# Hybrid attention and gated-linear-attention layer with top-4 mixture of experts

A Trainium2 kernel in raw Bass, and a series of changes to it. Each change is traced through the code, then its result is given.

The kernel normalises 256 tokens, projects them, runs softmax attention beside a chunked gated linear attention, adds the mixed result to the residual in `acc`, and then routes every token to four of 32 experts. Each engine has its own instruction stream, and named semaphores carry every dependency between streams, with `step` ordering dependent instructions on the vector engine. Expert weights stream in chunks of 2048 values per partition through the 16 slots of `ring`, with four `extra` buffers for chunks 12 to 15 of the first pass; `ring_full` announces a chunk and `chunks_used` frees its slot. One iteration handles two pairs of experts: the tensor engine packs the chosen tokens, multiplies up into banks 0 to 3 and down into banks 6 and 7, and spreads the gated result into banks 4 to 7, from which the vector engine adds it to `acc`.

## The inputs

The reference program's inputs, by name, type and shape:

~~~text
x: float32 [1, 256, 1024]
norm1_g: float32 [1, 1024]
w_in: float32 [1, 1024, 3088]
gla_gate_up: float32 [1, 16, 256]
gla_gate_bias: float32 [1, 256]
gla_norm_g: float32 [1, 128]
q_norm_g: float32 [1, 64]
k_norm_g: float32 [1, 64]
rel_bias: float32 [1, 8, 513]
w_out: float32 [1, 1024, 1024]
norm2_g: float32 [1, 1024]
router_w: float32 [1, 1024, 32]
router_b: float32 [1, 32]
moe_w_in: float32 [1, 32, 1024, 2048]
moe_b_in: float32 [1, 32, 2048]
moe_w_out: float32 [1, 32, 1024, 1024]
moe_b_out: float32 [1, 32, 1024]
~~~

## The kernel

This version passes the check below. Parts that the changes do not touch are left out, as marked.

~~~python
from contextlib import ExitStack
import concourse.bass as bass
from concourse import mybir
P = 128
D = 1024
S = 256
T = S // P
CHUNK = 64
NCH = S // CHUNK
KD = D // P
EPS = 1e-6
GH, GDK, GDV, GRANK, GTAU = 4, 64, 128, 16, 16.0
AH, ADH = 8, 64
REL_CLIP = 256
MASK_VALUE = -1e30
NE, TOPK, F = 32, 4, 1024
ALPHA, LIMIT = 1.702, 7.0
GROUP = 512
UNITS = 4
SPLITS = 3
AQ, AK, AV, GQK, GV, OG = range(6)
GROUP_COL = (1552, 2064, 2576, 0, 512, 1040)
LR_COL = 1024
SLOTS = 64
ROUNDS = S // SLOTS
PAIRS = 2
EPI = 2 * PAIRS
ITERS = NE // EPI
CHUNK_F = 2048
RING = 16
JOB_CHUNKS = 2 * KD + KD
ITER_CHUNKS = PAIRS * JOB_CHUNKS
EXTRA = 4
FIRST_EXTRA = RING - EXTRA
# ... lines 35 to 39 left out
ALU = mybir.AluOpType
ACT = mybir.ActivationFunctionType
AX = mybir.AxisListType.X
def build(nc, x, norm1_g, w_in, gla_gate_up, gla_gate_bias, gla_norm_g, q_norm_g, k_norm_g,
          rel_bias, w_out, norm2_g, router_w, router_b, moe_w_in, moe_b_in, moe_w_out,
          moe_b_out, out):
    with ExitStack() as ctx:
        def sb(name, shape, dt=F32):
            return ctx.enter_context(nc.sbuf_tensor(name, shape, dt))
        def sem(name):
            return ctx.enter_context(nc.semaphore(name))
        with nc.sbuf_tensor("split_parts", [P, 5 * CHUNK_F], F32R) as split_parts:
# ... lines 52 to 79 left out
        def part(base, off, *dims):
            n = 1
            for d in dims:
                n *= d
            v = base[:, off:off + n]
            if len(dims) == 1:
                return v
            names = "abc"[:len(dims)]
            return v.rearrange("p (%s) -> p %s" % (" ".join(names), " ".join(names)),
                               **{c: d for c, d in zip(names, dims)})
        def split_part(off, *dims):
            return part(parts, off, *dims)
# ... lines 92 to 145 left out
        bank = [ctx.enter_context(nc.psum_tensor(f"bank{i}", [P, 512], F32)) for i in range(8)]
# ... lines 147 to 155 left out
        result_ready = sem("result_ready")
        pool_step, ident_ready, consts_ready, bias_split = map(sem, ("pool_step", "ident_ready", "consts_ready", "bias_split"))
        vec_step, act_step = sem("vec_step"), sem("act_step")
        sq1, root1, rstd1 = map(sem, ("sq1", "root1", "rstd1"))
        router_scaled, low_rank_ready = map(sem, ("router_scaled", "low_rank_ready"))
        params_turned, gains_ready = map(sem, ("params_turned", "gains_ready"))
        hT_psum, hT_written, hT_high_ready, hT_low_ready = map(
            sem, ("hT_psum", "hT_written", "hT_high_ready", "hT_low_ready"))
        w_high_ready, w_low_ready, units_used = map(sem, ("w_high_ready", "w_low_ready", "units_used"))
        proj_ready = sem("proj_ready")
        lr_psum, lrT_psum, lr_ready, z_psum, abs_z, log_ready = map(sem, ("lr_psum", "lrT_psum", "lr_ready", "z_psum", "abs_z", "log_ready"))
        qk_squared, qk_summed, qk_root, qk_normed = map(sem, ("qk_squared", "qk_summed", "qk_root", "qk_normed"))
        qkT_psum, qkT_ready = map(sem, ("qkT_psum", "qkT_ready"))
        score_psum, score_ready, max_ready, exp_ready, prob_ready = map(
            sem, ("score_psum", "score_ready", "max_ready", "exp_ready", "prob_ready"))
        glaq_psum, glaq_ready = map(sem, ("glaq_psum", "glaq_ready"))
        rev_psum, rev_exp, kdec_ready = map(sem, ("rev_psum", "rev_exp", "kdec_ready"))
        probT_psum, probT_ready = map(sem, ("probT_psum", "probT_ready"))
        u_psum, state_ready = map(sem, ("u_psum", "state_ready"))
        att_psum, att_ready = map(sem, ("att_psum", "att_ready"))
        gate_sig, gla_psum, gla_squared, gla_summed, gla_root, gla_normed = map(
            sem, ("gate_sig", "gla_psum", "gla_squared", "gla_summed", "gla_root", "gla_normed"))
        glaT_psum, glaT_ready = map(sem, ("glaT_psum", "glaT_ready"))
        mix_psum, x1_ready = map(sem, ("mix_psum", "x1_ready"))
        sq2, root2, rstd2 = map(sem, ("sq2", "root2", "rstd2"))
        part0_ready, rest_ready, part1_ready, h2_ready = map(
            sem, ("part0_ready", "rest_ready", "part1_ready", "h2_ready"))
        x1T_psum, x1T_act, x1T_dve, logit_psum, top_ready, top_expd = map(
            sem, ("x1T_psum", "x1T_act", "x1T_dve", "logit_psum", "top_ready", "top_expd"))
        mask_ready, rank_psum, slots_ready, flags_ready = map(
            sem, ("mask_ready", "rank_psum", "slots_ready", "flags_ready"))
        gated_ready, bias_pick_ready = map(sem, ("gated_ready", "bias_pick_ready"))
        chunks_used, route_ready, pack_psum, pack_ready, hidden_psum = map(
            sem, ("chunks_used", "route_ready", "pack_psum", "pack_ready", "hidden_psum"))
        glu_clipped, lin_clipped, sig_ready, glu_ready, hidden_ready = map(
            sem, ("glu_clipped", "lin_clipped", "sig_ready", "glu_ready", "hidden_ready"))
        hiddenT_psum, hiddenT_ready, gatherT_psum, gatherT_ready = map(
            sem, ("hiddenT_psum", "hiddenT_ready", "gatherT_psum", "gatherT_ready"))
        y_psum, y_ready, comb_psum, comb_added = map(sem, ("y_psum", "y_ready", "comb_psum", "comb_added"))
        G1, G2, GN, GQ, GK = 0, KD, 2 * KD, 2 * KD + 1, 2 * KD + 2
        block = ctx.enter_context(nc.Block())
        def flag_column(quad, rnd):
            return (rnd - 1) * ITERS + quad
        def all_rounds(eng, run, no_more=None):
            run(0, 0, 0)
# ... lines 201 to 223 left out
        def _(sp):
            for t in range(T):
                sp.dma_start(acc[:, t, :], x[0, t * P:(t + 1) * P, :]).then_inc(x_in[t], 16)
            def load_group(g):
                c = GROUP_COL[g]
                sp.dma_start(w_buf[g], w_in[0, :, c:c + GROUP].rearrange("(k p) n -> p k n", p=P))\
                    .then_inc(w_in_full[g], 16)
            def fill(buf, full, quad, c):
                job, r = divmod(c, JOB_CHUNKS)
                if r < 2 * KD:
                    k, e = divmod(r, 2)
                    src = moe_w_in[0, bass.ds(quad * EPI + 2 * job + e, 1), k * P:(k + 1) * P, :]
                    dst = buf.rearrange("p (a f) -> p a f", a=1)
                    src = src.rearrange("a p f -> p a f")
                else:
                    k, e = divmod(r - 2 * KD, 2)
                    src = moe_w_out[0, bass.ds(quad * EPI + 2 * job + e, 1), 2 * k * P:2 * (k + 1) * P, :]
                    src = src.rearrange("a (k p) d -> p (a k) d", p=P)
                    dst = buf.rearrange("p (k d) -> p k d", k=2)
                sp.dma_start(dst, src).then_inc(full, 16)
            def fill_ring(slot, quad, c):
                fill(ring[:, slot, :], ring_full[slot], quad, c)
            def fill_extra(i):
                fill(extra[i], extra_full[i], 0, FIRST_EXTRA + i)
            for i in range(4):
                c = GROUP_COL[0]
                sp.dma_start(w_buf[0][:, 2 * i:2 * i + 2, :],
                             w_in[0, 2 * i * P:2 * (i + 1) * P, c:c + GROUP].rearrange("(k p) n -> p k n", p=P))\
                    .then_inc(w_first_full[i], 16)
            load_group(AK)
            sp.dma_start(params[8:16, :], norm2_g[0].rearrange("(k p) -> k p", p=P)).then_inc(params_in, 16)
            sp.dma_start(params[16:17, :], gla_norm_g).then_inc(params_in, 16)
            for row, g in ((17, q_norm_g), (18, k_norm_g)):
                for b in range(2):
# ... lines 258 to 274 left out
            def load_w_out(b):
                sp.dma_start(w_out_sb[:, 4 * b:4 * b + 4, :],
                             w_out[0, b * 512:(b + 1) * 512, :].rearrange("(k p) n -> p k n", p=P))\
                    .then_inc(w_out_full[b], 16)
# ... lines 279 to 281 left out
            sp.wait_ge(bias_split, 1)
            fill_ring(5, 0, 5)
            for b in range(2):
                sp.wait_ge(w_low_ready, UNITS * (GV + b + 1))
                load_w_out(b)
            sp.wait_ge(units_used, UNITS * 6)
            for slot in range(5):
                fill_ring(slot, 0, slot)
            sp.wait_ge(gla_summed, 2)
            sp.wait_ge(att_psum, 2)
            for slot in range(6, 12):
                fill_ring(slot, 0, slot)
            fill_extra(0)
            sp.wait_ge(glaT_psum, 2)
            fill_extra(2)
            sp.wait_ge(mix_psum, 4)
            fill_extra(1)
            for slot in range(12, RING):
                fill_ring(slot, 0, slot + RING)
            sp.wait_ge(h2_ready, 2)
            fill_extra(3)
            def run(it, quad, rnd):
                first = isinstance(it, int)
                for c in range(RING if first else 0, ITER_CHUNKS):
                    if first and FIRST_EXTRA + RING <= c < 2 * RING:
                        continue
                    sp.wait_ge(chunks_used, it * ITER_CHUNKS + c - RING + 1)
                    fill_ring(c % RING, quad, c)
            def store(n):
                dh, t = divmod(n, 2)
                cols = slice(dh * GROUP, (dh + 1) * GROUP)
                sp.dma_start(out[0, t * P:(t + 1) * P, cols], acc[:, t, cols]).then_inc(out_stored, 16)
            def store_after_round_0():
                for n in range(4):
                    sp.wait_ge(comb_added, 4 * PAIRS * ITERS - 3 + n)
                    store(n)
# ... lines 318 to 328 left out
            def step(ins):
                steps[0] += 1
                ins.then_inc(pool_step, 1)
                pool.wait_ge(pool_step, steps[0])
# ... lines 333 to 371 left out
        def _(act):
            act.dma_start(params[0:8, :], norm1_g[0].rearrange("(k p) -> k p", p=P)).then_inc(g1_in, 16)
            units = [0]
            def high_parts(count):
                for n in range(units[0], units[0] + count):
                    g, i = divmod(n, UNITS)
                    act.wait_ge(w_in_full[g] if g else w_first_full[i], 16)
                    if n >= SPLITS:
                        act.wait_ge(units_used, n - SPLITS + 1)
                    act.activation(w_high[n % SPLITS], w_buf[g][:, 2 * i:2 * i + 2, :], ACT.Copy)\
                        .then_inc(w_high_ready, 1)
                units[0] += count
            def hT_high_part(n):
                half, t = divmod(n, 2)
                act.wait_ge(hT_written, n + 1)
                act.activation(hT_high[:, 4 * half:4 * half + 4, t * P:(t + 1) * P],
                               hT[:, 4 * half:4 * half + 4, t * P:(t + 1) * P], ACT.Copy)\
                    .then_inc(hT_high_ready, 1)
# ... lines 390 to 406 left out
            def project_out(g):
                act.wait_ge(units_used, UNITS * (g + 1))
                for t in range(T):
                    act.activation(proj[:, t, g * GROUP:(g + 1) * GROUP], bank[4 + 2 * (g % 2) + t][:, :],
                                   ACT.Copy, scale=stat[:, t:t + 1]).then_inc(proj_ready, 1)
            def squares(g):
                act.wait_ge(proj_ready, 2 * g + 2)
                if g:
                    act.wait_ge(qk_summed, 2 * g)
                for t in range(T):
                    act.activation(square[:, t * GROUP:(t + 1) * GROUP], proj[:, t, g * GROUP:(g + 1) * GROUP],
                                   ACT.Square).then_inc(qk_squared, 1)
                act.wait_ge(qk_summed, 2 * g + 2)
                act.activation(stat[:, 32 + 16 * g:48 + 16 * g], stat[:, 64 + 16 * g:80 + 16 * g], ACT.Sqrt,
                               bias=eps[:, 0:1], scale=1.0 / ADH).then_inc(qk_root, 1)
# ... lines 422 to 448 left out
            def exps(t):
                act.wait_ge(max_ready, t + 1)
                for h in range(AH):
                    ins = act.activation(scores[t][:, h, :], scores[t][:, h, :], ACT.Exp,
                                         bias=stat[:, 8 + 8 * t + h:9 + 8 * t + h],
                                         accum_out=stat[:, 96 + 8 * t + h:97 + 8 * t + h])
                ins.then_inc(exp_ready, 1)
# ... lines 456 to 501 left out
            for t in range(T):
                act.wait_ge(x1_ready, (2, 4)[t])
                act.activation(squares2, acc[:, t, :], ACT.Square, accum_out=stat[:, t:t + 1]).then_inc(sq2, 1)
                act.wait_ge(sq2, t + 1)
# ... lines 506 to 515 left out
            for t in range(T):
                act.wait_ge(top_ready, t + 1)
                act.activation(top_exp[:, t, :], top_val[:, t, 0:TOPK], ACT.Exp, bias=stat[:, 4 + t:5 + t])\
                    .then_inc(top_expd, 1)
            def run(it, quad, rnd):
                for a in range(PAIRS):
                    j = it * PAIRS + a
# ... lines 523 to 533 left out
                    for dh in range(2):
                        act.wait_ge(y_psum, 2 * j + dh + 1)
                        act.activation(y_sb[:, dh, :], bank[6 + dh][:, :], ACT.Copy).then_inc(y_ready, 1)
            all_rounds(act, run)
        @block.vector
        def _(dve):
            steps = [0]
            def step(ins):
                steps[0] += 1
                ins.then_inc(vec_step, 1)
                dve.wait_ge(vec_step, steps[0])
# ... lines 545 to 548 left out
            def low_parts(count):
                for n in range(units[0], units[0] + count):
                    g, i = divmod(n, UNITS)
                    dve.wait_ge(w_high_ready, n + 1)
                    dve.tensor_tensor(w_low[n % SPLITS], w_buf[g][:, 2 * i:2 * i + 2, :], w_high[n % SPLITS],
                                      ALU.subtract)\
                        .then_inc(w_low_ready, 1)
                units[0] += count
            def hT_quarter(n):
                half, t = divmod(n, 2)
                dve.wait_ge(hT_psum, n + 1)
                g = gains[:, G1 + 4 * half:G1 + 4 * half + 4].unsqueeze(2)
                dve.tensor_tensor(hT[:, 4 * half:4 * half + 4, t * P:(t + 1) * P],
                                  bank[2 * t + half][:, :].rearrange("p (c s) -> p c s", c=4),
                                  g.to_broadcast([P, 4, P]), ALU.mult).then_inc(hT_written, 1)
            def hT_low_part(n):
                half, t = divmod(n, 2)
                dve.wait_ge(hT_high_ready, n + 1)
                at = slice(4 * half, 4 * half + 4), slice(t * P, (t + 1) * P)
                dve.tensor_tensor(hT_low[:, at[0], at[1]], hT[:, at[0], at[1]], hT_high[:, at[0], at[1]],
                                  ALU.subtract).then_inc(hT_low_ready, 1)
# ... lines 570 to 579 left out
            dve.wait_ge(root1, 1)
            dve.reciprocal(stat[:, 0:2], stat[:, 2:4]).then_inc(rstd1, 1)
            low_parts(2)
            dve.wait_ge(params_turned, 1)
            dve.tensor_copy(gains[:, KD:], bank[7][:, KD:19]).then_inc(gains_ready, 1)
            low_parts(2)
            def normalise(g):
                for t in range(T):
                    dve.wait_ge(qk_squared, 2 * g + t + 1)
                    dve.tensor_reduce(stat[:, 64 + 16 * g + 8 * t:72 + 16 * g + 8 * t],
                                      square[:, t * GROUP:(t + 1) * GROUP].rearrange("p (h d) -> p h d", h=AH),
                                      AX, ALU.add).then_inc(qk_summed, 1)
                dve.wait_ge(qk_root, g + 1)
                r = stat[:, 32 + 16 * g:48 + 16 * g]
                step(dve.reciprocal(r, r))
                for t in range(T):
                    v = proj[:, t, g * GROUP:(g + 1) * GROUP].rearrange("p (h d) -> p h d", h=AH)
                    rs = stat[:, 32 + 16 * g + 8 * t:40 + 16 * g + 8 * t].unsqueeze(2)
                    dve.tensor_tensor(v, v, rs.to_broadcast([P, AH, ADH]), ALU.mult).then_inc(qk_normed, 1)
            normalise(0)
            low_parts(4)
# ... lines 601 to 611 left out
            def add_bias(t):
# ... lines 613 to 618 left out
                else:
                    for n in range(4):
                        b, half = n % 2, n // 2
                        dve.wait_ge(score_psum, 3 + n)
                        dve.scalar_tensor_tensor(scores[1][:, 4 * half + b:4 * half + b + 3:2, :],
                                                 bank[n][:, :].rearrange("p (a k) -> p a k", a=2),
                                                 ADH ** -0.5, rel[1][:, 4 * half + b:4 * half + b + 3:2, ::-1],
                                                 ALU.mult, ALU.add).then_inc(score_ready, 1)
                dve.wait_ge(score_ready, (2, 6)[t])
                m = stat[:, 8 + 8 * t:16 + 8 * t]
                step(dve.tensor_reduce(m, scores[t], AX, ALU.max))
                dve.tensor_scalar(m, m, -1.0, None, ALU.mult).then_inc(max_ready, 1)
            def scale_probs(t):
                dve.wait_ge(exp_ready, t + 1)
                r = stat[:, 96 + 8 * t:104 + 8 * t]
                step(dve.reciprocal(r, r))
                dve.tensor_tensor(scores[t], scores[t], r.unsqueeze(2).to_broadcast([P, AH, P * (t + 1)]), ALU.mult)\
                    .then_inc(prob_ready, 1)
# ... lines 637 to 669 left out
            for t in range(T):
                dve.wait_ge(gla_squared, t + 1)
                dve.tensor_reduce(stat[:, 112 + 4 * t:116 + 4 * t],
                                  square[:, t * GROUP:(t + 1) * GROUP].rearrange("p (h d) -> p h d", h=GH),
                                  AX, ALU.add).then_inc(gla_summed, 1)
            dve.wait_ge(gla_root, 1)
            step(dve.reciprocal(stat[:, 120:128], stat[:, 120:128]))
            for t in range(T):
# ... lines 678 to 682 left out
                ins.then_inc(gla_normed, 1)
            def residual(t, dh):
                dve.wait_ge(mix_psum, 2 * t + dh + 1)
                v = acc[:, t, dh * GROUP:(dh + 1) * GROUP]
                dve.tensor_tensor(v, bank[(6, 7, 0, 1)[2 * t + dh]][:, :], v, ALU.add).then_inc(x1_ready, 1)
            def x1_turned(t):
                dve.wait_ge(x1T_psum, 2 * t + 2)
                dve.tensor_copy(x1T[:, 4:8, t * P:(t + 1) * P], bank[3 + 2 * t][:, :].rearrange("p (a b) -> p a b", a=4))\
                    .then_inc(x1T_dve, 1)
            def rms(t):
                dve.wait_ge(root2, t + 1)
                dve.reciprocal(stat[:, t:t + 1], stat[:, 2 + t:3 + t]).then_inc(rstd2, 1)
            def split_rest(t):
                dve.wait_ge(part0_ready, t + 1)
                dve.scalar_tensor_tensor(h2_rest, acc[:, t, :], stat[:, t:t + 1], h2_parts[0][:, t, :],
                                         ALU.mult, ALU.subtract).then_inc(rest_ready, 1)
            def split_last(t):
                dve.wait_ge(part1_ready, t + 1)
                dve.tensor_tensor(h2_parts[2][:, t, :], h2_rest, h2_parts[1][:, t, :], ALU.subtract)\
                    .then_inc(h2_ready, 1)
            def choose(t):
                dve.wait_ge(logit_psum, t + 1)
                logit = route_tmp[:, t, :]
                step(dve.scalar_tensor_tensor(logit, bank[6 + t][:, 0:NE], stat[:, t:t + 1], b_router[:, :],
                                              ALU.mult, ALU.add))
                step(dve.max(top_val[:, t, :], logit))
                step(dve.max_index(top_idx[:, t, :], top_val[:, t, :], logit))
                dve.tensor_scalar(stat[:, 4 + t:5 + t], top_val[:, t, 0:1], -1.0, None, ALU.mult).then_inc(top_ready, 1)
                step(dve.tensor_copy(top_idx_f[:, t, :], top_idx[:, t, :]))
                step(dve.tensor_tensor(onehot[:, TOPK * t:TOPK * (t + 1), :],
                                       expert_iota[:, :].unsqueeze(1).to_broadcast([P, TOPK, NE]),
                                       top_idx_f[:, t, 0:TOPK].unsqueeze(2).to_broadcast([P, TOPK, NE]),
                                       ALU.is_equal))
                dve.tensor_reduce(mask[:, t, :], onehot[:, TOPK * t:TOPK * (t + 1), :].rearrange("p k e -> p e k"),
                                  AX, ALU.add).then_inc(mask_ready, 1)
            def pick_biases(a, quad):
                dve.tensor_scalar(bias_pick[a], expert_diff[:, :], pair_first[:, bass.ds(quad * PAIRS + a, 1)], None,
                                  ALU.is_equal).then_inc(bias_pick_ready, 1)
            residual(0, 0)
            residual(0, 1)
            residual(1, 0)
            x1_turned(0)
            rms(0)
            split_rest(0)
            residual(1, 1)
            split_last(0)
            x1_turned(1)
            rms(1)
            choose(0)
            split_rest(1)
            choose(1)
            pick_biases(0, 0)
            dve.wait_ge(top_expd, 2)
            step(dve.tensor_reduce(stat[:, 4:6], top_exp[:, :, :], AX, ALU.add))
            step(dve.reciprocal(stat[:, 4:6], stat[:, 4:6]))
            step(dve.tensor_tensor(top_exp[:, :, :], top_exp[:, :, :],
                                   stat[:, 4:6].unsqueeze(2).to_broadcast([P, T, TOPK]), ALU.mult))
            for t in range(T):
                ins = dve.tensor_tensor(gated_hot[:, TOPK * t:TOPK * (t + 1), :], onehot[:, TOPK * t:TOPK * (t + 1), :],
                                        top_exp[:, t, :].unsqueeze(2).to_broadcast([P, TOPK, NE]), ALU.mult)
            step(ins)
            for t in range(T):
                dve.tensor_reduce(gates[:, t, :], gated_hot[:, TOPK * t:TOPK * (t + 1), :].rearrange("p k e -> p e k"),
                                  AX, ALU.add)
            dve.wait_ge(rank_psum, 1)
            rank = route_tmp
            step(dve.scalar_tensor_tensor(rank, bank[4][:, 0:T * NE].rearrange("p (t e) -> p t e", t=T), 1.0,
                                          mask[:, :, :], ALU.add, ALU.mult))
            for r in range(ROUNDS):
                ins = dve.tensor_scalar(slot_of[:, :, r, :], rank, -1.0 - SLOTS * r, None, ALU.add)
            ins.then_inc(slots_ready, 1)
            dve.wait_ge(slots_ready, 1)
            def find_rounds():
                step(dve.tensor_reduce(counts[0:1, 32:40], bank[5][0:1, 0:NE].rearrange("p (q e) -> p q e", e=EPI),
                                       AX, ALU.max))
                for r in range(1, ROUNDS):
                    dve.tensor_scalar(flags[0:1, flag_column(0, r):flag_column(0, r) + ITERS], counts[0:1, 32:40],
                                      float(SLOTS * r), None, ALU.is_gt)
                step(dve.tensor_reduce(counts[0:1, 40:41], counts[0:1, 32:40], AX, ALU.max))
                dve.tensor_scalar(flags[0:1, 24:25], counts[0:1, 40:41], float(SLOTS), None, ALU.is_gt)\
                    .then_inc(flags_ready, 1)
            def route(j, a, quad, rnd, gated):
                for e in range(2):
                    for t in range(T):
                        n = quad * EPI + 2 * a + e
                        at = slot_of[:, t, rnd, bass.ds(n, 1)]
                        if gated:
                            ins = dve.tensor_scalar(pick_gated[a][:, t, e * SLOTS:(e + 1) * SLOTS], slot_iota[:, :],
                                                    at, gates[:, t, bass.ds(n, 1)], ALU.is_equal, ALU.mult)
                        else:
                            ins = dve.tensor_scalar(pick[a][:, t, e * SLOTS:(e + 1) * SLOTS], slot_iota[:, :],
                                                    at, None, ALU.is_equal)
                ins.then_inc(gated_ready if gated else route_ready, 1)
            def packed(j, a):
                for n in range(2):
                    dve.wait_ge(pack_psum, 2 * j + n + 1)
                    g = gains[:, G2 + 4 * n:G2 + 4 * n + 4].unsqueeze(2)
                    dve.tensor_tensor(xeT[a][:, 4 * n:4 * n + 4, :], bank[6 + n][:, :].rearrange("p (c s) -> p c s", c=4),
                                      g.to_broadcast([P, 4, P]), ALU.mult).then_inc(pack_ready, 1)
            def hidden(j):
                for hf in range(2):
# ... lines 784 to 788 left out
                for hf in range(2):
                    dve.wait_ge(sig_ready, 2 * j + hf + 1)
                    dve.tensor_tensor(sig[:, hf, :], glu_c[:, hf, :], sig[:, hf, :], ALU.mult).then_inc(glu_ready, 1)
                    dve.wait_ge(glu_ready, 2 * j + hf + 1)
                    dve.scalar_tensor_tensor(act_t[:, hf, :], lin_c[:, hf, :], 1.0, sig[:, hf, :], ALU.add, ALU.mult)\
                        .then_inc(hidden_ready, 1)
            def combine(j):
                for n in range(4):
                    dh, t = divmod(n, 2)
                    dve.wait_ge(comb_psum, 3 * j + max(n, 1))
                    v = acc[:, t, dh * GROUP:(dh + 1) * GROUP]
                    dve.tensor_tensor(v, bank[4 + n][:, :], v, ALU.add).then_inc(comb_added, 1)
            def run(it, quad, rnd):
                j = it * PAIRS
                first = isinstance(it, int)
                if not first:
                    dve.wait_ge(comb_psum, 3 * j)
                    pick_biases(0, quad)
                route(j, 0, quad, rnd, False)
                if first:
                    split_last(1)
                    find_rounds()
                pick_biases(1, quad)
                route(j + 1, 1, quad, rnd, False)
                route(j, 0, quad, rnd, True)
                route(j + 1, 1, quad, rnd, True)
                packed(j, 0)
                hidden(j)
                packed(j + 1, 1)
                combine(j)
                hidden(j + 1)
                combine(j + 1)
            all_rounds(dve, run)
            dve.drain().then_inc(result_ready, 1)
        @block.tensor
        def _(pe):
# ... lines 825 to 865 left out
            def turn_low_rank():
                pe.wait_ge(low_rank_ready, 2)
                for t in range(T):
                    ins = pe.transpose(bank[1][0:GRANK, t * P:(t + 1) * P], low_rank[:, t, :], ident[:, :])
                ins.then_inc(lrT_psum, 1)
# ... lines 871 to 950 left out
            for pr in range(4):
                for b in range(2):
                    h = 2 * pr + b
                    o_ = bank[pr // 2][64 * b:64 * b + 64, (pr % 2) * S:(pr % 2) * S + S]
                    vc = AV * GROUP + h * ADH
                    pe.matmul(o_, proj[:, 0, vc:vc + ADH], probT[0][:, h, :], start=True, stop=False)
                    ins = pe.matmul(o_[:, P:S], proj[:, 1, vc:vc + ADH], probT[1][:, h, :], start=False, stop=True)
                if pr % 2:
                    ins.then_inc(att_psum, 1)
            for n in range(NCH):
                t, c = divmod(n, 2)
                pe.wait_ge(state_ready, 4 if n == 0 else n + 1)
                for pr in range(2):
                    ins = pe.matmul(bank[2 + t][64 * c:64 * c + 64, pr * S:(pr + 1) * S],
                                    gla_qT[:, pr, n * CHUNK:(n + 1) * CHUNK], state[:, n, pr, :], start=True, stop=True)
                if c:
                    ins.then_inc(gla_psum, 1)
            def mix(t, first_k, cols=(0, 1)):
                for dh in cols:
                    for k in range(first_k, first_k + 4):
                        ins = pe.matmul(bank[(6, 7, 0, 1)[2 * t + dh]][:, :], mixT[:, k, t * P:(t + 1) * P],
                                        w_out_sb[:, k, dh * GROUP:(dh + 1) * GROUP], start=(k == 4), stop=(k == 3))
                    if first_k == 0:
                        ins.then_inc(mix_psum, 1)
            def turn_x1(t, half):
                pe.wait_ge(x1_ready, 2 * t + half + 1)
                for k in range(4 * half, 4 * half + 4):
                    ins = pe.transpose(bank[2 + 2 * t + half][:, (k % 4) * P:(k % 4 + 1) * P],
                                       acc[:, t, k * P:(k + 1) * P], ident[:, :])
                ins.then_inc(x1T_psum, 1)
            def logits(t):
                pe.wait_ge(x1T_act, t + 1)
                for k in range(KD):
                    if k == 4:
                        pe.wait_ge(x1T_dve, t + 1)
                    ins = pe.matmul(bank[6 + t][:, 0:NE], x1T[:, k, t * P:(t + 1) * P], w_router[:, k, :],
                                    start=(k == 0), stop=(k == KD - 1))
                ins.then_inc(logit_psum, 1)
            pe.wait_ge(w_out_full[0], 16)
            pe.wait_ge(w_out_full[1], 16)
# ... lines 991 to 1016 left out
            pe.matmul(bank[4][:, NE:2 * NE], ones[:, :], mask[:, 0, :], start=True, stop=False)
            pe.matmul(bank[4][:, NE:2 * NE], before[:, :], mask[:, 1, :], start=False, stop=True).then_inc(rank_psum, 1)
            def pack(j, a, first, halves=(0, 1)):
                pe.wait_ge(route_ready, j + 1)
# ... lines 1021 to 1024 left out
                for c in range(4 * halves[0], 4 * halves[-1] + 4):
                    for t in range(T):
                        for i in range(3):
# ... lines 1028 to 1030 left out
                            if a == 1 and c == 0 and t == 0 and i == 0:
                                ins.then_inc(chunks_used, 1)
                    if c % 4 == 3:
                        ins.then_inc(pack_psum, 1)
            def chunk(c, first):
                return extra[c - FIRST_EXTRA] if first and FIRST_EXTRA <= c < RING else ring[:, c % RING, :]
            def arrived(it, c, first):
                if first and FIRST_EXTRA <= c < RING:
                    pe.wait_ge(extra_full[c - FIRST_EXTRA], 16)
                    return
                fills = c // RING + (1 if c % RING < FIRST_EXTRA else 0)
                pe.wait_ge(ring_full[c % RING], it * (16 * (ITER_CHUNKS // RING)) + 16 * fills)
            def hidden_bias(j, a, first):
                pe.wait_ge(bias_pick_ready, j + 1)
                if first:
                    pe.wait_ge(bias_split, 1)
                    pe.wait_ge(x1_ready, 4)
                    pe.wait_ge(x1T_act, 1)
                    pe.wait_ge(x1T_dve, 1)
# ... lines 1050 to 1052 left out
                for n in range(4):
                    pe.matmul(bank[n][:, :], bias_pick[a], bias_parts[:, n * GROUP:(n + 1) * GROUP],
                              start=True, stop=False, skip_group_check=True)
            def up(it, j, a, first):
                hidden_bias(j, a, first)
                if first:
                    pack(j, 0, True, (0,))
                for k in range(KD):
# ... lines 1061 to 1067 left out
                    for n in (0, 2, 1, 3):
                        for e in range(2):
# ... lines 1070 to 1072 left out
                            if n == 3 and (e == 0 or k < KD - 1):
                                ins.then_inc(chunks_used, 1)
                        if k == KD - 1:
                            ins.then_inc(hidden_psum, 1)
            def turn(j, a, first):
                if not first:
                    pe.wait_ge(comb_added, 4 * j)
                for hf in range(2):
                    pe.wait_ge(hidden_ready, 2 * j + hf + 1)
                    for i in range(4):
                        ins = pe.transpose(bank[4 + hf][:, i * P:(i + 1) * P], act_t[:, hf, i * P:(i + 1) * P], ident[:, :])
                        if a == 1 and hf == 0 and i == 0:
                            ins.then_inc(chunks_used, 1)
                    ins.then_inc(hiddenT_psum, 1)
                pe.wait_ge(gated_ready, j + 1)
                for t in range(T):
                    ins = pe.transpose(bank[0][:, t * P:(t + 1) * P], pick_gated[a][:, t, :], ident[:, :])
                ins.then_inc(gatherT_psum, 1)
            def down(it, j, a, first):
                pe.wait_ge(pack_ready, 2 * j + 4 if a == 0 else 2 * j + 2)
                pe.wait_ge(hiddenT_ready, 2 * j + 2)
                for dh in range(2):
                    c0 = 2 * D + dh * GROUP
                    pe.matmul(bank[6 + dh][:, :], bias_pick[a], bias_parts[:, c0:c0 + GROUP],
                              start=True, stop=False, skip_group_check=True)
                for i in range(KD // 2):
                    c = a * JOB_CHUNKS + 2 * KD + 2 * i
                    arrived(it, c, False)
                    arrived(it, c + 1, False)
                    last = i == KD // 2 - 1
                    for kk, dh in ((0, 0), (1, 0), (0, 1), (1, 1)) if last else ((0, 0), (0, 1), (1, 0), (1, 1)):
                        for e in range(2):
                            f = kk * D + dh * GROUP
                            ins = pe.matmul(bank[6 + dh][64 * e:64 * e + 64, :],
                                            actT[:, 2 * i + kk, 64 * e:64 * e + 64],
                                            ring[:, (c + e) % RING, f:f + GROUP], start=False, stop=last and kk == 1,
                                            skip_group_check=True)
                            if kk == 1 and dh == 1 and (e == 0 or not last):
                                ins.then_inc(chunks_used, 1)
                        if last and kk == 1:
                            ins.then_inc(y_psum, 1)
            def spread(j):
                pe.wait_ge(gatherT_ready, j + 1)
                for n in range(4):
                    dh, t = divmod(n, 2)
                    pe.wait_ge(y_ready, 2 * j + 1 + dh)
                    ins = pe.matmul(bank[4 + n][:, :], gatherT[:, t * P:(t + 1) * P], y_sb[:, dh, :],
                                    start=True, stop=True)
                    ins.then_inc(comb_psum if n else chunks_used, 1)
            def run(it, quad, rnd):
                first = isinstance(it, int)
                j = it * PAIRS
                if not first:
                    pack(j, 0, False)
                up(it, j, 0, first)
                pack(j + 1, 1, False)
                turn(j, 0, first)
                down(it, j, 0, first)
                spread(j)
                up(it, j + 1, 1, False)
                turn(j + 1, 1, False)
                down(it, j + 1, 1, False)
                spread(j + 1)
            all_rounds(pe, run)
_INS = ['x', 'norm1_g', 'w_in', 'gla_gate_up', 'gla_gate_bias', 'gla_norm_g', 'q_norm_g', 'k_norm_g',
        'rel_bias', 'w_out', 'norm2_g', 'router_w', 'router_b', 'moe_w_in', 'moe_b_in', 'moe_w_out', 'moe_b_out']
_OUTS = [((1, S, D), 'float32')]
def kernel(**inputs):
# ... lines 1141 to 1146 left out
    for name in _INS:
        a = _np.ascontiguousarray(inputs[name])
        arrays[f"in_{name}_dram"] = a
        args.append(nc.dram_tensor(f"in_{name}_dram", a.shape, _mybir.dt.from_np(a.dtype), kind="ExternalInput").ap())
    for i, (shape, dtype) in enumerate(_OUTS):
        dt = _mybir.dt.from_np(_np.dtype(dtype))
        args.append(nc.dram_tensor(f"out_{i}_dram", shape, dt, kind="ExternalOutput").ap())
# ... lines 1154 to 1157 left out
~~~

## The check

Each version is built for the chip and then run in the instruction-level simulator with its race detector on. The run must end, and the outputs must be finite and agree with the reference within bounds. A version can fail by a data race (a PSUM bank conflict among them), a semaphore race, a deadlock, NaN or inf, wrong values, a read of memory that it has not written, or a refusal by the build. The simulator fills memory that was never written with NaN and refuses most reads of bytes that still belong to an earlier tile.

## Change 1, to the kernel above

This one passes the check and is taken as given; a later change starts from it.

~~~diff
--- before.py
+++ after.py
@@ -761,6 +761,20 @@
                 step(dve.tensor_reduce(counts[0:1, 40:41], counts[0:1, 32:40], AX, ALU.max))
                 dve.tensor_scalar(flags[0:1, 24:25], counts[0:1, 40:41], float(SLOTS), None, ALU.is_gt)\
                     .then_inc(flags_ready, 1)
+            def spread_gates():
+                dve.wait_ge(top_expd, 2)
+                step(dve.tensor_reduce(stat[:, 4:6], top_exp[:, :, :], AX, ALU.add))
+                step(dve.reciprocal(stat[:, 4:6], stat[:, 4:6]))
+                step(dve.tensor_tensor(top_exp[:, :, :], top_exp[:, :, :],
+                                       stat[:, 4:6].unsqueeze(2).to_broadcast([P, T, TOPK]), ALU.mult))
+                for t in range(T):
+                    ins = dve.tensor_tensor(gated_hot[:, TOPK * t:TOPK * (t + 1), :], onehot[:, TOPK * t:TOPK * (t + 1), :],
+                                            top_exp[:, t, :].unsqueeze(2).to_broadcast([P, TOPK, NE]), ALU.mult)
+                step(ins)
+                for t in range(T):
+                    ins = dve.tensor_reduce(gates[:, t, :], gated_hot[:, TOPK * t:TOPK * (t + 1), :].rearrange("p k e -> p e k"),
+                                      AX, ALU.add)
+                step(ins)
             def route(j, a, quad, rnd, gated):
                 for e in range(2):
                     for t in range(T):
~~~

## Change 2, on top of change 1

This one passes the check and is taken as given; later changes start from it.

~~~diff
--- before.py
+++ after.py
@@ -176,7 +176,7 @@
         gate_sig, gla_psum, gla_squared, gla_summed, gla_root, gla_normed = map(
             sem, ("gate_sig", "gla_psum", "gla_squared", "gla_summed", "gla_root", "gla_normed"))
         glaT_psum, glaT_ready = map(sem, ("glaT_psum", "glaT_ready"))
-        mix_psum, x1_ready = map(sem, ("mix_psum", "x1_ready"))
+        att_mixed, mix_psum, x1_ready = map(sem, ("att_mixed", "mix_psum", "x1_ready"))
         sq2, root2, rstd2 = map(sem, ("sq2", "root2", "rstd2"))
         part0_ready, rest_ready, part1_ready, h2_ready = map(
             sem, ("part0_ready", "rest_ready", "part1_ready", "h2_ready"))
@@ -236,10 +236,10 @@
                     dst = buf.rearrange("p (a f) -> p a f", a=1)
                     src = src.rearrange("a p f -> p a f")
                 else:
-                    k, e = divmod(r - 2 * KD, 2)
-                    src = moe_w_out[0, bass.ds(quad * EPI + 2 * job + e, 1), 2 * k * P:2 * (k + 1) * P, :]
-                    src = src.rearrange("a (k p) d -> p (a k) d", p=P)
-                    dst = buf.rearrange("p (k d) -> p k d", k=2)
+                    k = r - 2 * KD
+                    src = moe_w_out[0, bass.ds(quad * EPI + 2 * job, 2), k * P:(k + 1) * P, :]
+                    src = src.rearrange("a p d -> p a d")
+                    dst = buf.rearrange("p (a d) -> p a d", a=2)
                 sp.dma_start(dst, src).then_inc(full, 16)
             def fill_ring(slot, quad, c):
                 fill(ring[:, slot, :], ring_full[slot], quad, c)
@@ -294,9 +294,12 @@
             fill_extra(0)
             sp.wait_ge(glaT_psum, 2)
             fill_extra(2)
+            sp.wait_ge(att_mixed, 1)
+            for slot in range(14, RING):
+                fill_ring(slot, 0, slot + RING)
             sp.wait_ge(mix_psum, 4)
             fill_extra(1)
-            for slot in range(12, RING):
+            for slot in range(12, 14):
                 fill_ring(slot, 0, slot + RING)
             sp.wait_ge(h2_ready, 2)
             fill_extra(3)
@@ -732,18 +735,7 @@
             split_rest(1)
             choose(1)
             pick_biases(0, 0)
-            dve.wait_ge(top_expd, 2)
-            step(dve.tensor_reduce(stat[:, 4:6], top_exp[:, :, :], AX, ALU.add))
-            step(dve.reciprocal(stat[:, 4:6], stat[:, 4:6]))
-            step(dve.tensor_tensor(top_exp[:, :, :], top_exp[:, :, :],
-                                   stat[:, 4:6].unsqueeze(2).to_broadcast([P, T, TOPK]), ALU.mult))
-            for t in range(T):
-                ins = dve.tensor_tensor(gated_hot[:, TOPK * t:TOPK * (t + 1), :], onehot[:, TOPK * t:TOPK * (t + 1), :],
-                                        top_exp[:, t, :].unsqueeze(2).to_broadcast([P, TOPK, NE]), ALU.mult)
-            step(ins)
-            for t in range(T):
-                dve.tensor_reduce(gates[:, t, :], gated_hot[:, TOPK * t:TOPK * (t + 1), :].rearrange("p k e -> p e k"),
-                                  AX, ALU.add)
+            split_last(1)
             dve.wait_ge(rank_psum, 1)
             rank = route_tmp
             step(dve.scalar_tensor_tensor(rank, bank[4][:, 0:T * NE].rearrange("p (t e) -> p t e", t=T), 1.0,
@@ -820,7 +812,7 @@
                     pick_biases(0, quad)
                 route(j, 0, quad, rnd, False)
                 if first:
-                    split_last(1)
+                    spread_gates()
                     find_rounds()
                 pick_biases(1, quad)
                 route(j + 1, 1, quad, rnd, False)
@@ -986,6 +978,8 @@
                                         w_out_sb[:, k, dh * GROUP:(dh + 1) * GROUP], start=(k == 4), stop=(k == 3))
                     if first_k == 0:
                         ins.then_inc(mix_psum, 1)
+                    elif t == 1 and dh == 1:
+                        ins.then_inc(att_mixed, 1)
             def turn_x1(t, half):
                 pe.wait_ge(x1_ready, 2 * t + half + 1)
                 for k in range(4 * half, 4 * half + 4):
@@ -1109,22 +1103,19 @@
                     c0 = 2 * D + dh * GROUP
                     pe.matmul(bank[6 + dh][:, :], bias_pick[a], bias_parts[:, c0:c0 + GROUP],
                               start=True, stop=False, skip_group_check=True)
-                for i in range(KD // 2):
-                    c = a * JOB_CHUNKS + 2 * KD + 2 * i
+                for k in range(KD):
+                    c = a * JOB_CHUNKS + 2 * KD + k
                     arrived(it, c, False)
-                    arrived(it, c + 1, False)
-                    last = i == KD // 2 - 1
-                    for kk, dh in ((0, 0), (1, 0), (0, 1), (1, 1)) if last else ((0, 0), (0, 1), (1, 0), (1, 1)):
+                    for dh in range(2):
                         for e in range(2):
-                            f = kk * D + dh * GROUP
-                            ins = pe.matmul(bank[6 + dh][64 * e:64 * e + 64, :],
-                                            actT[:, 2 * i + kk, 64 * e:64 * e + 64],
-                                            ring[:, (c + e) % RING, f:f + GROUP], start=False, stop=last and kk == 1,
+                            f = e * D + dh * GROUP
+                            ins = pe.matmul(bank[6 + dh][64 * e:64 * e + 64, :], actT[:, k, 64 * e:64 * e + 64],
+                                            ring[:, c % RING, f:f + GROUP], start=False, stop=(k == KD - 1),
                                             skip_group_check=True)
-                            if kk == 1 and dh == 1 and (e == 0 or not last):
-                                ins.then_inc(chunks_used, 1)
-                        if last and kk == 1:
+                        if k == KD - 1:
                             ins.then_inc(y_psum, 1)
+                        elif dh == 1:
+                            ins.then_inc(chunks_used, 1)
             def spread(j):
                 pe.wait_ge(gatherT_ready, j + 1)
                 for n in range(4):
~~~

## Change 3, on top of change 2

~~~diff
--- before.py
+++ after.py
@@ -812,7 +812,7 @@
                     pick_biases(0, quad)
                 route(j, 0, quad, rnd, False)
                 if first:
-                    spread_gates()
+                    split_last(1)
                     find_rounds()
                 pick_biases(1, quad)
                 route(j + 1, 1, quad, rnd, False)
~~~

The change replaces the `spread_gates()` call in the vector engine's first `run` with `split_last(1)`, which is also called earlier, before the wait on `rank_psum`. Two things are to be checked: whether `gates` is written before the gated `route` reads it, and whether every write of `h2_parts[2][:, 1, :]` is ordered before the reads in `pack` that `h2_ready` guards.

In the version it starts from, the vector engine's first `run` computes `gates[:, t, :]` through the `spread_gates()` call between `route(j, 0, quad, rnd, False)` and `find_rounds()`. The diff takes that call away, so `route(j, 0, quad, rnd, True)` multiplies by gates that `run` has not computed. This fault enters at that gated `route`, which stands behind the repeated `split_last(1)`, `find_rounds()` and `route(j + 1, 1, quad, rnd, False)` in the vector engine's program order.

`split_last(1)` writes `h2_parts[2][:, 1, :]` and raises `h2_ready` by 1. In the version it starts from, one call for each `t` brings the count to 2, so an unchanged wait asks for 2 or less. Here a third call, writing the `t` = 1 bytes again, follows the `route` that raises `route_ready` to 1.

In `up`, `hidden_bias` needs `bias_pick_ready` at 1, given by `pick_biases(0, 0)`; then `pack(j, 0, True, (0,))` needs `route_ready` at 1. Both increments precede the repeated subtraction, and `h2_ready` is already 2. The matmul on the third part at `c` = 0, `t` = 1 therefore reads those bytes unordered with that write: a data race, likely met before the gated `route` reads `gates`.

Verdict: it fails with a data race.

Result: the version failed with a data race.

~~~text
RaceCondition: Single-core race (core 0)
READ(area) without proper synchronization with prior op WRITE(area) which is DVE instruction #129, but this READ is only synchronized with DVE instructions through #128.
Prior Instruction I-2726 : DVE TensorTensor wait:S[part1_ready]>=2 out=[dt.bfloat16@area_set+13312:[[30208, 128], [1, 1024]]] in=[dt.float32@area_set+9216:[[15104, 128], [1, 1024]], dt.bfloat16@area_set+11264:[[30208, 128], [1, 1024]]] op=AluOpType.subtract  update:S[h2_ready]++1
Current Instruction I-4420 :  PE Matmult out=[dt.float32@bank6_set:[[512, 128], [1, 128]]] in=[dt.bfloat16@area_set+27392:[[30208, 128], [1, 128]], dt.bfloat16@area_set+13312:[[30208, 128], [1, 128]]] start_tensor_calc=False stop_tensor_calc=True tile_size=(128, 128) tile_position=(0, 0) 
~~~

## Change 4, on top of change 2

~~~diff
--- before.py
+++ after.py
@@ -236,10 +236,10 @@
                     dst = buf.rearrange("p (a f) -> p a f", a=1)
                     src = src.rearrange("a p f -> p a f")
                 else:
-                    k = r - 2 * KD
-                    src = moe_w_out[0, bass.ds(quad * EPI + 2 * job, 2), k * P:(k + 1) * P, :]
-                    src = src.rearrange("a p d -> p a d")
-                    dst = buf.rearrange("p (a d) -> p a d", a=2)
+                    k, e = divmod(r - 2 * KD, 2)
+                    src = moe_w_out[0, bass.ds(quad * EPI + 2 * job + e, 1), 2 * k * P:2 * (k + 1) * P, :]
+                    src = src.rearrange("a (k p) d -> p (a k) d", p=P)
+                    dst = buf.rearrange("p (k d) -> p k d", k=2)
                 sp.dma_start(dst, src).then_inc(full, 16)
             def fill_ring(slot, quad, c):
                 fill(ring[:, slot, :], ring_full[slot], quad, c)
~~~

The change makes `fill` load each `moe_w_out` chunk as two consecutive row blocks of one expert, leaving `down` untouched. Two things are to be checked: whether the half of `ring[:, c % RING, :]` that `down` selects with `e * D` holds row block `k` of expert `e`, and whether the one chunk named in `arrived(it, c, False)` contains everything the matmuls of that `k` read.

Number the output chunks of a pair by q = `r - 2 * KD`, 0 to 7. The new `fill` takes `k, e = divmod(r - 2 * KD, 2)`, so chunk q holds expert q % 2, with row block 2(q // 2) in its first 1024 columns and the next block in its second 1024. `down` visits chunk q with `k` = q and slices at `f = e * D + dh * GROUP`, pairing that half with `actT[:, k, 64 * e:64 * e + 64]`.

At q = 0 and `e` = 1, the activations are block 0 of the second expert, while the half holds block 1 of the first expert. At q = 1 and `e` = 0, activations of block 1 of the first expert meet block 0 of the second. Only even q with `e` = 0 and odd q with `e` = 1 match, 8 of the 16 pairings.

`arrived(it, c, False)` waits for one chunk, and both halves that this `k` reads lie in `ring[:, c % RING, :]`. Each fill still moves 2048 values per partition and adds 16, so every wait holds. Half of the `actT` products summed into banks 6 and 7 use wrong weights, and the output is wrong.

Verdict: it gives wrong values.

Result: the version gave wrong values.

~~~text
output 0 (1, 256, 1024): relative error 2.807e-01 (under 2e-2 is asked for); farthest at (0, 0, 574): 2.21279239654541 for -0.5147489309310913
~~~

## Change 5, on top of change 2

~~~diff
--- before.py
+++ after.py
@@ -294,12 +294,9 @@
             fill_extra(0)
             sp.wait_ge(glaT_psum, 2)
             fill_extra(2)
-            sp.wait_ge(att_mixed, 1)
-            for slot in range(14, RING):
-                fill_ring(slot, 0, slot + RING)
             sp.wait_ge(mix_psum, 4)
             fill_extra(1)
-            for slot in range(12, 14):
+            for slot in range(12, RING):
                 fill_ring(slot, 0, slot + RING)
             sp.wait_ge(h2_ready, 2)
             fill_extra(3)
~~~

The change drops the sync queue's wait on `att_mixed` and fills ring slots 12 to 15 together after `mix_psum` reaches 4 and `fill_extra(1)`. Two things are to be checked: whether `mix_psum` at 4 implies the last read of the bytes slots 14 and 15 overwrite, and whether those slots' `ring_full` counts still match what `arrived` expects, with no wait depending on the earlier order.

In the version it starts from, slots 14 and 15 are filled behind `att_mixed` at 1, raised by the last matmul of `mix` with `first_k` = 4, `t` = 1, `dh` = 1, in bank 1. The fourth `mix_psum` increment that `residual(1, 1)` awaits closes that bank's sum. `start=(k == 4)` and `stop=(k == 3)` put k = 4 to 7 ahead of k = 0 to 3. The Trainium skill's TensorE page states that matmuls complete in program order, so `mix_psum` at 4 implies `att_mixed` at 1; the earlier SP waits still stand in front too.

Chunks 30 and 31 are the first that `arrived` expects in slots 14 and 15: `fills` is 31 // 16 + 0 = 1, so the wait is for 16. The merged loop still issues `fill_ring(slot, 0, slot + RING)` once for each, and SP's `run` skips 28 to 31.

No circle forms. The first `hidden_bias` needs `x1_ready` at 4, which `residual(1, 1)` raises only after `mix_psum` reaches 4. PE has therefore finished `mix` before any ring wait in `up`. `fill_extra(1)` keeps its own `mix_psum` wait, and nothing on SP now waits for `att_mixed`.

Verdict: it passes the check.

Result: the version passed the check.
